# A change to a kernel

A Trainium2 kernel in Tile. Each change is traced through the code before it is run; then its result is given, and at the end why.

## The inputs

From the reference program:

~~~python
D_MODEL = 2048
BATCH = 1
SEQ = 256
DEPTH = 1
CHUNK = 64
CONV_W = 3
D_CONV = D_MODEL
N_HEADS = 16
N_KV_HEADS = 4
HEAD_DIM = 128
GROUP = N_HEADS // N_KV_HEADS
D_ATTN = N_HEADS * HEAD_DIM
D_KV = N_KV_HEADS * HEAD_DIM
IDX_HEADS = 16
IDX_DIM = 64
IDX_W_SCALE = (IDX_HEADS * IDX_DIM) ** -0.5
TOPK_MAX = 256
Q_BLOCK = 128
D_FF = 5632
ALPHA = (2.0 * DEPTH) ** 0.25
BETA = (8.0 * DEPTH) ** -0.25
LN_EPS = 1e-5
N_MOD = 6
_IN_SIZES = (D_CONV, D_CONV, D_CONV,
             D_ATTN, D_KV, D_KV,
             IDX_HEADS * IDX_DIM, IDX_DIM, IDX_HEADS,
             D_MODEL, D_MODEL)
D_IN = sum(_IN_SIZES)
kernel_name = "hybrid_shortconv_dsa_convffn_deepnorm_adaln"
_first_inputs = setup_inputs
_narrow_inputs = setup_inputs
~~~

The reference program's inputs, by name, type and shape:

~~~text
x: float32 [1, 256, 2048]
c: float32 [1, 2048]
w_cond: float32 [1, 2048, 12288]
b_cond: float32 [1, 12288]
w_in: float32 [1, 2048, 14416]
conv_a: float32 [1, 3, 2048]
idx_kn_g: float32 [1, 64]
idx_kn_b: float32 [1, 64]
w_a: float32 [1, 2048, 2048]
w_b: float32 [1, 2048, 2048]
w_o: float32 [1, 2048, 2048]
ln1_g: float32 [1, 2048]
ln1_b: float32 [1, 2048]
w_up: float32 [1, 2048, 11264]
conv_f: float32 [1, 3, 5632]
w_down: float32 [1, 5632, 2048]
ln2_g: float32 [1, 2048]
ln2_b: float32 [1, 2048]
~~~

## The kernel

This version passes the check below. Parts that the changes do not touch are left out, as marked.

~~~python
from contextlib import ExitStack
import numpy as np
import concourse.bass as bass
import concourse.tile as tile
from concourse import mybir
from concourse._compat import with_exitstack
from concourse.masks import make_identity
F32 = mybir.dt.float32
F32R = mybir.dt.float32r
AF = mybir.ActivationFunctionType
ALU = mybir.AluOpType
AX = mybir.AxisListType
P = 128
D = 2048
S = 256
KB = D // P
NT = S // P
G4 = 4
# ... lines 19 to 21 left out
HEADS, KVH, HD = 16, 4, 128
IH, IDIM = 16, 64
TOPK = 64
CHUNK = 64
EPS = 1e-5
ALPHA = 2.0 ** 0.25
LOGIT_SCALE = HD ** -0.5
IDX_SCALE = (IH * IDIM) ** -0.5
NEG = -3.0e38
# ... lines 31 to 40 stand in the diff
    def __init__(self, src, mm, after, width, cond, hold, by_hand):
        self.src, self.mm, self.after, self.width = src, mm, after, width
        self.cond, self.hold, self.by_hand = cond, hold, by_hand
        self.r = self.w = None
class Load:
    def __init__(self, src, width, use):
        self.src, self.width, self.use = src, width, use
@with_exitstack
def hybrid_block(ctx: ExitStack, tc: tile.TileContext, t, out):
    nc = tc.nc
    PSUM = bass.MemoryType.PSUM
    const = ctx.enter_context(tc.tile_pool(name="const", bufs=1))
    wts = ctx.enter_context(tc.tile_pool(name="wts", bufs=1))
    acts = ctx.enter_context(tc.tile_pool(name="acts", bufs=1))
    tmp = ctx.enter_context(tc.tile_pool(name="tmp", bufs=1))
    psum = ctx.enter_context(tc.tile_pool(name="psum", bufs=1, space=PSUM))
    stream = []
    def step(src, mm=None, after=None, width=D, cond=0.0, hold=None, by_hand=False):
        s = Step(src, mm, after, width, cond, hold, by_hand)
        stream.append(s)
        return s
    def do(f, *a):
        stream.append(lambda: f(*a))
    def mark():
        m = object()
        stream.append(m)
        return m
# ... lines 68 to 76 stand in the diff
        return psum.tile([P, 512], F32, tag="at", bufs=3, name=name)
    def raw(src, width=D):
        r = wts.tile([P, D], F32, tag="raw", bufs=LOADS, name="raw")
        nc.sync.dma_start(r[:, :width], src)
        return r
    def upper(s, r):
        n = s.width
        hi = wts.tile([P, D], F32R, tag="hi", bufs=4, name="hi")
        nc.scalar.copy(hi[:, :n], r[:, :n])
        s.r, s.w = r, (hi,)
    def lower(s):
        n, r, (hi,) = s.width, s.r, s.w
# ... lines 89 to 99 stand in the diff
    class Split:
        def __init__(self, name):
# ... lines 102 to 108 stand in the diff
            return x[:, b % 2, 0, :], x[:, b % 2, 1, :]
        def both(self, b):
            return self.pair(b)[:, b % 2].rearrange("p a b -> p (a b)")
    def wstat(ps, w, x, m=P):
        hi, lo = w
        for k in range(KB):
            wh, wl = hi[:, k * m:(k + 1) * m], lo[:, k * m:(k + 1) * m]
            nc.tensor.matmul(ps, wh, x.both(k), start=k == 0, stop=k == KB - 1, skip_group_check=True)
# ... lines 117 to 122 stand in the diff
        hi, lo = w
        for c in range(0, 512, cols):
            y = ps[:, c:c + cols]
            for i in range(G4):
                xh, xl = x.parts(b0 + i)
                o = i * 512 + c
                wh, wl = hi[:, o:o + cols], lo[:, o:o + cols]
                a, z = first and i == 0, last and i == G4 - 1
# ... lines 131 to 188 stand in the diff
    def later_dot():
        return dot(*later.pop(0))
    u = Split("u")
    xt = {}
    def xload(g, a=0, b=G4):
# ... lines 194 to 226 stand in the diff
    dst = qi + [kT, vt] + q + [x for pair in zip(cc, ch) for x in pair]
    assert len(dst) == NSEG
    by_token = [3, *range(8, NSEG)]
    def seg_blocks(ps, w, k, i, n, c, first, last):
        hi, lo = w
        xh, xl = u.parts(k)
        a = slice(i * n + c * P, i * n + (c + 1) * P)
        nc.tensor.matmul(ps, hi[:, a], xh, start=first, stop=False, skip_group_check=True)
        nc.tensor.matmul(ps, hi[:, a], xl, start=False, stop=False, skip_group_check=True)
        nc.tensor.matmul(ps, lo[:, a], xh, start=False, stop=last, skip_group_check=True)
    def seg_tokens(ps, w, k0, k1, n, first=True, last=True):
        hi, lo = w
        for m in range(NT):
            s = slice(m * P, (m + 1) * P)
            for k in range(k0, k1):
                xh, xl = u.parts(k)
                a = slice((k - k0) * n, (k - k0 + 1) * n)
                nc.tensor.matmul(ps[m], xh[:, s], hi[:, a], start=first and k == k0, stop=False)
                nc.tensor.matmul(ps[m], xh[:, s], lo[:, a], start=False, stop=False)
                nc.tensor.matmul(ps[m], xl[:, s], hi[:, a], start=False, stop=last and k == k1 - 1)
    def seg_unit(sg, j, w, ps):
        k0, k1, u0, _, n = SEGS[sg]
# ... lines 249 to 255 left out
    def seg_end(sg, j, ps):
        k0, _, u0, _, n = SEGS[sg]
        x = dst[u0 + j * n // 512]
        for h, p in enumerate(ps):
# ... lines 260 to 264 left out
            if k0 == 0:
                nc.scalar.copy(y, p)
            else:
                nc.vector.tensor_add(y, y, p)
    made = [0]
    def ahead(k):
# ... lines 271 to 344 stand in the diff
            rs = tmp.tile([P, 1], F32, tag="rs", bufs=2, name="rs")
            nc.vector.bn_stats(st, pn[:, :64])
            nc.vector.bn_aggr(mv, st)
# ... lines 348 to 485 stand in the diff
            k0, k1, u0, _, n = SEGS[sg]
            def mm(w, sg=sg, k0=k0, k1=k1, n=n, ps=ps):
                if sg == 5:
                    ps += [bank("s"), bank("s")]
                seg_tokens(ps, w, k0, k1, n, sg == 5, sg == 6)
# ... lines 491 to 499 stand in the diff
        def mm(w, ps=ps):
            ps.append(bank("cb"))
# ... lines 502 to 513 stand in the diff
            def mm(w, g=g):
                if g == 0:
# ... lines 516 to 522 stand in the diff
            if n == 0:
                sg.append(rows_tile("sg"))
# ... lines 525 to 557 stand in the diff
    st = tmp.tile([P, NT, 8, 6], F32, tag="stats", bufs=1, name="st1")
    u2 = Split("u2")
    def gate_rows():
        gm.extend(flat(x)[:, h * 512:(h + 1) * 512] for x in (act("gm"), act("gm")) for h in range(2))
        row_of(mod[:, 2, :], gm)
# ... lines 563 to 566 left out
    def gated_rows(c, n, p, cols=512):
        for h in range(0, 512, cols):
            a = slice(h, h + cols)
            y = v[c][:, n, a]
            nc.vector.tensor_mul(y, gm[c][:, a], p[:, a])
            nc.vector.scalar_tensor_tensor(y, xrs[c][:, n, a], ALPHA, y, op0=ALU.mult, op1=ALU.add)
            for i in range(h, h + cols, 256):
                nc.vector.bn_stats(st[:, n, (c * 512 + i) // 256, :], v[c][:, n, i:i + 256])
    def moments(st, n):
        mv = tmp.tile([P, 2], F32, tag="mv", bufs=2, name="mv")
        rs = tmp.tile([P, 1], F32, tag="rs", bufs=2, name="rs")
        nc.vector.bn_aggr(mv, st[:, n].rearrange("p a b -> p (a b)"))
        rstd(rs, mv[:, 1:2])
        return mv[:, 0:1], rs
    def offset(mean, rs):
# ... lines 582 to 587 stand in the diff
        pm = []
        for g in range(4 if c < 3 else 1):
            def mm(w, g=g, pm=pm):
                if g == 0:
                    pm += [bank("m0"), bank("m1")]
# ... lines 593 to 599 stand in the diff
        nc.vector.tensor_mul(ab[:, 1, :], ln1[:, 1, :], mod[:, 4, :])
        nc.vector.tensor_add(ab[:, 1, :], ab[:, 1, :], mod[:, 3, :])
    do(gains)
    po = pm
    ends = [step(t["w_o"][12 + g]) for g in (1, 2, 3)]
    def normed(n, rs, off, on_act):
# ... lines 606 to 615 left out
        x = tmp.tile([P, G4, P], F32, tag="rl", bufs=3, name="u2")
# ... lines 617 to 628 left out
        hi, lo = w[:, :, 0, n * P:(n + 1) * P], w[:, :, 1, n * P:(n + 1) * P]
# ... lines 630 to 645 left out
        pts = [abank("zT"), abank("zT"), abank("zT"), bank("zT")]
# ... lines 647 to 686 left out
    def output(n):
# ... lines 688 to 691 left out
        for c in range(4):
            y = v[c][:, n, :]
            nc.vector.scalar_tensor_tensor(y, y, rs, ln2[c][:, 1, :], op0=ALU.mult, op1=ALU.add)
            nc.sync.dma_start(out[n * P:(n + 1) * P, c * 512:(c + 1) * 512], y)
    def channel(h, f, f0, hold):
        pa, pg, y = [], [], []
        def mm_a(w):
            pa.append(bank("ha"))
# ... lines 700 to 708 stand in the diff
            if f > 0:
                wstat(pg[0], w, u2)
                return
            hi, lo = w
            for k in range(KB):
                nc.tensor.matmul(pg[0], hi[:, k * P:(k + 1) * P], u2.both(k), start=k == 0, stop=False,
                                 skip_group_check=True)
            for k in range(KB):
                nc.tensor.matmul(pg[0][:, :S], lo[:, k * P:(k + 1) * P], u2.parts(k)[0], start=False,
# ... lines 718 to 726 stand in the diff
            stream.append(up1)
        else:
            step(t["w_up"][NFF + f], mm_g, after_g, cond=0.37, hold=hold)
    def down_rows(c, n, p, half, cols=512):
        for i in range(0, 512, cols):
            a = slice(i, i + cols)
            x = v[c][:, n, a]
            y = tmp.tile([P, 512], F32, tag="rl", bufs=3, name="yd")[:, :cols]
            nc.vector.tensor_mul(y, gf[c][:, a], p[:, a])
            if half == 0:
                nc.vector.scalar_tensor_tensor(x, x, ALPHA, y, op0=ALU.mult, op1=ALU.add)
                continue
            nc.vector.tensor_add(x, x, y)
            for j in range(i, i + cols, 256):
                nc.vector.bn_stats(st2[:, n, (c * 512 + j) // 256, :], v[c][:, n, j:j + 256])
# ... lines 742 to 749 left out
    for half, (f0, f1) in enumerate(((0, FF1), (FF1, NFF))):
# ... lines 751 to 763 left out
        ng = (f1 - f0) // G4
        for c in range(4):
            pm = []
            final = half == 1 and c == 3
            for g in range(ng - 3 if final else ng):
                def mm(w, g=g, pm=pm, h=h, ng=ng):
                    if g == 0:
                        pm += [bank("y0"), bank("y1")]
# ... lines 772 to 779 stand in the diff
                    for n in range(NT):
                        for i, s in enumerate(last):
                            xstat(pm[n], s.w, h, (ng - 3 + i) * G4, n, False, i == 2, 256 if n and i == 2 else 512)
                        if n == 0:
                            down_rows(3, 0, pm[0], 1)
                            output(0)
                    down_rows(3, 1, pm[1], 1, 256)
# ... lines 787 to 832 stand in the diff
                x()
                continue
            while len(begun) < min(used + LOADS, len(loads)):
                begin()
# ... lines 837 to 848 left out
def _layout(a):
    x, w_in = a["x"][0], a["w_in"][0]
    both = np.stack([w_in[:, C_C:C_H].reshape(D, 4, 512), w_in[:, C_H:C_Q].reshape(D, 4, 512)], 2)
    seg = np.concatenate([w_in[:, a:b] for a, b in (
        (C_QI, C_KI), (C_K, C_V), (C_V, C_QI), (C_Q, C_K))] + [both.reshape(D, 2 * D)], 1)
    return {
        "x": x.reshape(NT, P, D).transpose(1, 0, 2),
        "x_t": x.T.reshape(KB // G4, G4, P, S).transpose(0, 2, 1, 3),
# ... lines 857 to 862 stand in the diff
        **{f"w_s{i}": _segment(seg, *g) for i, g in enumerate(SEGS)},
        "conv_a": a["conv_a"][0].reshape(3, KB, P).transpose(2, 1, 0),
        "idx_gb": np.stack([a["idx_kn_g"][0], a["idx_kn_b"][0]], 1),
        "w_a": _rows(a["w_a"][0]),
# ... lines 867 to 891 left out
~~~

## The check

Each version is built for the chip and then run in the instruction-level simulator with its race detector on. The run must end, and the outputs must be finite and agree with the reference within bounds. A version can fail by a data race, a semaphore race, a deadlock, NaN or inf, wrong values, a read of memory that it has not written, or a refusal by the build. The simulator fills memory that was never written with NaN and refuses most reads of bytes that still belong to an earlier tile. Tile gives a tile its slot at its first write; tiles of one tag take their slots in the order in which the code first writes them, while other ready work may be reordered; a deadlock over slots is found when the kernel is built. The race detector takes semaphore waits and drains, with what follows from them, as order. Queue order serves between TensorE's matmuls and transposes, except in the row-tile case below; on another engine it does not order a compute instruction's write after an earlier compute instruction's read, whatever the distance. It also counts as data races, when nothing orders them, two engines on one PSUM bank and 32-partition quadrant, reads included; two matmuls from different row tiles of one tiling mode into one bank and quadrant; and two Pool instructions in which different Q7 cores both read or both write the same 16 partitions, the cores being counted from each operand's start partition. A wait on an engine's compute instruction covers its earlier compute instructions. Most reads of SBUF or PSUM bytes last written under another tensor's name are refused, padding included.

## Change 1, to the kernel above

~~~diff
--- before.py
+++ after.py
@@ -31,10 +31,10 @@
 TAKEN = -3.3e38
 OFF = -1.0e37
 NSEG = 16
-SEGS = ((0, 2, 0, 8, 512), (2, 4, 0, 8, 512), (0, 4, 8, 16, 512), (4, 8, 0, 16, 512),
+SEGS = ((0, 2, 4, 8, 512), (2, 4, 0, 8, 512), (0, 4, 8, 16, 512), (4, 8, 0, 16, 512),
         (8, 16, 0, 8, 256), (8, 12, 8, 16, 512), (12, 16, 8, 16, 512))
 AHEAD = 3
-LOADS = 4
+LOADS = 3
 C_B, C_C, C_H, C_Q, C_K, C_V, C_QI, C_KI, C_GA, C_GB = (
     0, 2048, 4096, 6144, 8192, 8704, 9216, 10240, 10320, 12368)
 class Step:
@@ -68,9 +68,9 @@
     def row(ap, n0, n):
         return bass.AP(tensor=ap.tensor, offset=ap.offset + n0, ap=[[0, P], [1, n]])
     def act(name, dt=F32):
-        return acts.tile([P, G4, S], dt, tag="act", bufs=25, name=name)
+        return acts.tile([P, G4, S], dt, tag="act", bufs=27, name=name)
     def rows_tile(name):
-        return acts.tile([P, NT, 512], F32, tag="act", bufs=25, name=name)
+        return acts.tile([P, NT, 512], F32, tag="act", bufs=27, name=name)
     def bank(name):
         return psum.tile([P, 512], F32, tag="mm", bufs=5, name=name)
     def abank(name):
@@ -89,11 +89,6 @@
         lo = wts.tile([P, D], F32R, tag="lo", bufs=4, name="lo")
         nc.vector.tensor_sub(lo[:, :n], r[:, :n], hi[:, :n].bitcast(F32))
         s.w = hi, lo
-    def parts(s):
-        def use(r):
-            upper(s, r)
-            lower(s)
-        return Load(s.src, s.width, use)
     def split(hi, lo, x):
         nc.scalar.copy(hi, x)
         nc.vector.tensor_sub(lo, x, hi.bitcast(F32))
@@ -102,7 +97,7 @@
             self.name, self.tiles = name, []
         def pair(self, b):
             if b // 2 == len(self.tiles):
-                self.tiles.append(acts.tile([P, 2, 2, S], F32R, tag="act", bufs=25, name=f"{self.name}{b}"))
+                self.tiles.append(acts.tile([P, 2, 2, S], F32R, tag="act", bufs=27, name=f"{self.name}{b}"))
             return self.tiles[b // 2]
         def parts(self, b):
             x = self.pair(b)
@@ -117,6 +112,7 @@
             nc.tensor.matmul(ps[:, :S], wl, x.parts(k)[0], start=False, stop=k == KB - 1, skip_group_check=True)
     def total(dst, ps):
         nc.scalar.copy(dst, ps[:, S:])
+        yield 2
         nc.vector.tensor_add(dst, dst, ps[:, :S])
     def xstat(ps, w, x, b0, n, first=False, last=False, cols=512):
         s = slice(n * P, (n + 1) * P)
@@ -131,58 +127,51 @@
                 nc.tensor.matmul(y, xh[:, s], wh, start=a, stop=False, skip_group_check=True)
                 nc.tensor.matmul(y, xh[:, s], wl, start=False, stop=False, skip_group_check=True)
                 nc.tensor.matmul(y, xl[:, s], wh, start=False, stop=z, skip_group_check=True)
-    def row_of(cols, dst):
-        for g in range(4):
+    def row_of(cols, dst, g0=0):
+        for g, x in enumerate(dst, g0):
             ps = abank("row")
             for i in range(4):
                 k = 4 * g + i
                 nc.tensor.transpose(ps[:, i * P:(i + 1) * P], cols[:, k:k + 1].to_broadcast([P, P]), ident)
-            nc.scalar.copy(dst[g], ps)
+            nc.scalar.copy(x, ps)
     def flat(x):
         return x.rearrange("p a b -> p (a b)")
-    queues = {"attend": [], "conv": []}
-    def beside(queue, work, *a):
-        do(lambda: queues[queue].append(work(*a)))
-    def piece(queue):
-        while queues[queue]:
-            try:
-                next(queues[queue][0])
-                return
-            except StopIteration:
-                queues[queue].pop(0)
-    def drain(queue):
-        while queues[queue]:
-            piece(queue)
+    ends_, sides = [], []
+    def spawn(work, threads=sides):
+        threads.append([work, 1])
+    def beside(work, *a):
+        do(lambda: spawn(work(*a)))
+    def hop(phase):
+        for threads in (ends_, sides):
+            for th in list(threads):
+                if th[1] == phase:
+                    try:
+                        th[1] = next(th[0])
+                    except StopIteration:
+                        threads.remove(th)
+    def drain():
+        while ends_ or sides:
+            for phase in (1, 2, 3):
+                hop(phase)
+    const_mhalf = const.tile([P, 1], F32)
     c_col = const.tile([P, KB], F32)
-    nc.sync.dma_start(c_col, t["c"])
-    nc.scalar.activation(c_col, c_col, AF.Silu)
     ident = const.tile([P, P], F32)
-    make_identity(nc, ident)
     c_b = tmp.tile([P, D], F32, tag="row", name="c_b")
     bcond = const.tile([P, 6, KB], F32)
-    mhalf = const.tile([P, 1], F32)
-    nc.vector.memset(mhalf, -0.5)
     mod = const.tile([P, 6, KB], F32)
     half_sums = const.tile([P, 2, 2], F32)
     conv_a = const.tile([P, KB, 3], F32)
     conv_f = const.tile([P, NFF, 3], F32)
     ln1 = const.tile([P, 2, KB], F32)
     idx_gb = const.tile([P, 2, 2], F32)
-    nc.vector.memset(idx_gb, 0.0)
-    def keep_warm(n):
-        ps = abank("warm")
-        for _ in range(n):
-            nc.tensor.transpose(ps[:, :P], ident, ident)
-    def dot(p, k, halves=False):
+    mhalf = const_mhalf
+    def dot(p, k):
         def use(r):
-            for h in range(2 if halves else 1):
-                a = slice(h * 1024, (h + 1) * 1024) if halves else slice(0, D)
-                nc.vector.scalar_tensor_tensor(
-                    r[:, a], r[:, a], 1.0, c_b[:, a], op0=ALU.mult, op1=ALU.mult,
-                    accum_out=half_sums[:, p, h:h + 1] if halves else mod[:, p, k:k + 1])
+            nc.vector.scalar_tensor_tensor(
+                r, r, 1.0, c_b, op0=ALU.mult, op1=ALU.mult, accum_out=mod[:, p, k:k + 1])
             if p > 1 and k == KB - 1:
                 nc.vector.tensor_add(mod[:, p], mod[:, p], bcond[:, p])
-        return Load(t["w_cond"][p * KB + k], -D if halves else D, use)
+        return Load(t["w_cond"][p * KB + k], D, use)
     later = [(p, k) for p in (2, 3, 4, 5) for k in range(KB)]
     def conditioned(p):
         stream.append(p)
@@ -194,33 +183,29 @@
         if g not in xt:
             xt[g] = act(f"xt{g}")
         nc.sync.dma_start(xt[g][:, a:b], t["x_t"][g][:, a:b])
+    def modulate(k):
+        g, i = divmod(k, G4)
+        hi, lo = u.parts(k)
+        shift, scale = mod[:, 0, k:k + 1], mod[:, 1, k:k + 1]
+        x = xt[g][:, i, :]
+        nc.scalar.activation(hi, x, AF.Identity, scale=scale, bias=shift)
+        if k == 0:
+            nc.vector.tensor_scalar(x, x, scale, shift, op0=ALU.mult, op1=ALU.add)
+            nc.vector.tensor_sub(lo, x, hi.bitcast(F32))
+        else:
+            nc.scalar.activation(x, x, AF.Identity, scale=scale, bias=shift)
+            nc.gpsimd.tensor_sub(lo, x, hi.bitcast(F32))
     def modulated(k):
         g, i = divmod(k, G4)
-        if k == 0:
-            stream.extend([dot(0, 0, True), dot(1, 0, True)])
-        else:
-            if i == 0:
-                do(xload, g)
-            stream.extend([dot(0, k), dot(1, k)])
+        if i == 0:
+            do(xload, g)
+        stream.extend([dot(0, k), dot(1, k)])
+        do(lambda: nc.vector.tensor_add(mod[:, :2, k], mod[:, :2, k], bcond[:, :2, k]))
         def make():
-            hi, lo = u.parts(k)
-            shift, scale = mod[:, 0, k:k + 1], mod[:, 1, k:k + 1]
-            x = xt[g][:, i, :]
-            if k == 0:
-                nc.vector.tensor_scalar_add(bcond[:, 1:3], bcond[:, 1:3], 1.0)
-                nc.vector.tensor_scalar_add(bcond[:, 4:], bcond[:, 4:], 1.0)
-                nc.vector.tensor_add(half_sums[:, :, 0], half_sums[:, :, 0], bcond[:, :2, k])
-                nc.vector.tensor_add(mod[:, :2, k], half_sums[:, :, 0], half_sums[:, :, 1])
-            else:
-                nc.vector.tensor_add(mod[:, :2, k], mod[:, :2, k], bcond[:, :2, k])
-            nc.scalar.activation(hi, x, AF.Identity, scale=scale, bias=shift)
-            if k == 0:
-                nc.vector.tensor_scalar(x, x, scale, shift, op0=ALU.mult, op1=ALU.add)
-                nc.vector.tensor_sub(lo, x, hi.bitcast(F32))
-            else:
-                nc.scalar.activation(x, x, AF.Identity, scale=scale, bias=shift)
-                nc.gpsimd.tensor_sub(lo, x, hi.bitcast(F32))
-        do(make)
+            modulate(k)
+            return
+            yield
+        beside(make)
     qi, kT, q = [act(f"qi{g}") for g in range(2)], act("kT"), [act(f"q{g}") for g in range(4)]
     vt = rows_tile("v")
     cc, ch = [[rows_tile(f"{x}{g}") for g in range(4)] for x in ("cc", "ch")]
@@ -271,74 +256,135 @@
         while made[0] < k:
             modulated(made[0])
             made[0] += 1
-    def segment(sg, to, first=0, each=None, cond=0.0):
+    def segment(sg, to, each=None, cond=0.0):
         k0, k1, u0, u1, n = SEGS[sg]
         num = (u1 - u0) * 512 // n
         start = max(made[0], k1)
         ahead(k1)
-        for j in range(first, num):
+        for j in range(num):
             ps = []
             def mm(w, j=j, ps=ps):
                 ps += [bank("s") for _ in range(n // 256)]
                 seg_unit(sg, j, w, ps)
-            step(t[f"w_s{sg}"][j], mm, lambda j=j, ps=ps: seg_end(sg, j, ps), (k1 - k0) * n, cond)
+            def after(j=j, ps=ps):
+                seg_end(sg, j, ps)
+                return
+                yield
+            step(t[f"w_s{sg}"][j], mm, after, (k1 - k0) * n, cond)
             ahead(start + min(to - start, (to - start) * (j + 2) // num))
             if each:
                 each(j)
-    lead_k, lead_end, _, _, lead_n = SEGS[0]
-    lead = [Step(t["w_s0"][j], None, None, (lead_end - lead_k) * lead_n, 0.0, None, True) for j in range(2)]
     lead_ps = []
-    def lead_mm(k):
-        if k == lead_k:
-            lead_ps.extend([bank("s"), bank("s")] for _ in lead)
-        for s, ps in zip(lead, lead_ps):
-            for c in range(lead_n // P):
-                seg_blocks(ps[c // 2][:, c % 2 * S:(c % 2 + 1) * S], s.w, k, k - lead_k, lead_n, c,
-                           k == lead_k and c % 2 == 0, k == lead_end - 1)
+    def lead_mm(k, w):
+        hi, lo = w
+        for j in range(4):
+            if k == 0:
+                lead_ps.append([(bank if 2 * j + i < 5 else abank)("lead") for i in range(2)])
+            ps = lead_ps[j]
+            a = slice(j * 512, (j + 1) * 512)
+            if j in by_token:
+                seg_tokens(ps, (hi[:, a], lo[:, a]), k, k + 1, 512, k == 0, k == 1)
+                continue
+            for c in range(4):
+                seg_blocks(ps[c // 2][:, c % 2 * S:(c % 2 + 1) * S], w, k, j, 512, c,
+                           k == 0 and c % 2 == 0, k == 1)
+    def lead_split(r, w, j):
+        a = slice(j * 512, (j + 1) * 512)
+        nc.scalar.copy(w[0][:, a], r[:, a])
+        nc.vector.tensor_sub(w[1][:, a], r[:, a], w[0][:, a].bitcast(F32))
+    def first():
+        nc.sync.dma_start(c_col, t["c"])
+        nc.scalar.activation(c_col, c_col, AF.Silu)
+        make_identity(nc, ident)
+        nc.vector.memset(mhalf, -0.5)
+        nc.vector.memset(idx_gb, 0.0)
+        cond = [flat(act("cond")) for _ in range(4)]
+        for i in range(3):
+            nc.sync.dma_start(cond[i], t["w_c0"][i // 2][:, i % 2 * 1024:(i % 2 + 1) * 1024])
+        xload(0, 0, 1)
+        r = wts.tile([P, D], F32, tag="raw", bufs=LOADS, name="raw")
+        nc.sync.dma_start(r[:, :512], t["w_l"][0][:, :512])
+        nc.sync.dma_start(cond[3], t["w_c0"][1][:, 1024:])
+        nc.sync.dma_start(bcond, t["b_cond"])
+        for j in range(1, 4):
+            nc.sync.dma_start(r[:, j * 512:(j + 1) * 512], t["w_l"][0][:, j * 512:(j + 1) * 512])
+        nxt = [[flat(act("cond")) for _ in range(2)] for _ in range(2)]
+        for p in range(2):
+            for h in range(2):
+                nc.sync.dma_start(nxt[p][h], t["w_cond"][p * KB + 1][:, h * 1024:(h + 1) * 1024])
+        xload(0, 1, G4)
+        q = wts.tile([P, D], F32, tag="raw", bufs=LOADS, name="raw")
+        nc.sync.dma_start(q, t["w_l"][1])
+        ps = abank("cond")
+        for i in range(4):
+            for k in range(8 * (i % 2), 8 * (i % 2) + 8):
+                nc.tensor.matmul(ps[:, i // 2:i // 2 + 1], cond[i][:, k % 8 * P:(k % 8 + 1) * P], c_col[:, k:k + 1],
+                                 start=k == 0, stop=k == KB - 1, skip_group_check=True)
+            if i < 3:
+                for g in ((0,), (1,), (2, 3))[i]:
+                    row_of(c_col, [c_b[:, g * 512:(g + 1) * 512]], g)
+        w = [[wts.tile([P, D], F32R, tag=x, bufs=4, name=x) for x in ("hi", "lo")] for _ in range(2)]
+        nc.vector.tensor_scalar_add(bcond[:, 1:3], bcond[:, 1:3], 1.0)
+        nc.vector.tensor_scalar_add(bcond[:, 4:], bcond[:, 4:], 1.0)
+        lead_split(r, w[0], 0)
+        nc.vector.tensor_add(mod[:, :2, 0], ps[:, :2], bcond[:, :2, 0])
+        modulate(0)
+        for j in range(1, 4):
+            lead_split(r, w[0], j)
+        lead_mm(0, w[0])
+        for p in range(2):
+            for h in range(2):
+                nc.vector.scalar_tensor_tensor(
+                    nxt[p][h], nxt[p][h], 1.0, c_b[:, h * 1024:(h + 1) * 1024], op0=ALU.mult, op1=ALU.mult,
+                    accum_out=half_sums[:, p, h:h + 1])
+        nc.vector.tensor_add(half_sums[:, :, 0], half_sums[:, :, 0], bcond[:, :2, 1])
+        nc.vector.tensor_add(mod[:, :2, 1], half_sums[:, :, 0], half_sums[:, :, 1])
+        modulate(1)
+        made[0] = 2
+        for j in range(4):
+            lead_split(q, w[1], j)
+        lead_mm(1, w[1])
+    def lead_ends():
+        for j in range(4):
+            for h in range(2):
+                nc.scalar.copy(flat(dst[j])[:, h * 512:(h + 1) * 512], lead_ps[j][h])
     def constants():
         nc.sync.dma_start(conv_a, t["conv_a"])
         nc.sync.dma_start(conv_f, t["conv_f"])
         nc.sync.dma_start(ln1, t["ln1_cols"])
         for j in range(2):
             nc.sync.dma_start(idx_gb[64 * j:64 * j + 64, j, :], t["idx_gb"])
-    do(row_of, c_col, [c_b[:, g * 512:(g + 1) * 512] for g in range(4)])
-    do(keep_warm, 40)
-    do(xload, 0, 0, 1)
-    do(lambda: nc.sync.dma_start(bcond, t["b_cond"]))
-    ahead(1)
-    stream.extend(parts(s) for s in lead)
-    do(lead_mm, lead_k)
-    do(keep_warm, 20)
-    do(xload, 0, 1, G4)
-    ahead(2)
-    do(lead_mm, lead_k + 1)
-    for j in range(2):
-        do(lambda j=j: seg_end(0, j, lead_ps[j]))
-    segment(0, 4, 2)
+    do(first)
+    made[0] = 2
+    stream.extend(["split", "split"])
+    do(lead_ends)
+    segment(0, 4)
     segment(1, 5)
     do(constants)
     segment(2, 8)
     def conv3(dst, x, w):
-        nc.scalar.activation(dst, x, AF.Copy, scale=w[:, 2:3])
         for j in (1, 2):
             nc.vector.scalar_tensor_tensor(
                 dst[:, j:], x[:, :S - j], w[:, 2 - j:3 - j], dst[:, j:], op0=ALU.mult, op1=ALU.add)
     def t1k(name):
-        return tmp.tile([P, S], F32, tag="t1k", bufs=4, name=name)
+        return tmp.tile([P, S], F32, tag="t1k", bufs=5, name=name)
     off = []
     def rstd(dst, var):
         nc.vector.tensor_scalar_add(dst, var, EPS)
         nc.gpsimd.tensor_tensor(dst, dst, mhalf, op=ALU.pow)
     def indexer():
+        yield 3
         zz = tmp.tile([P, NT, 2, P], F32, tag="rl", bufs=3, name="zz")
         nc.vector.memset(zz, 0.0)
         kiT = tmp.tile([P, 2, S], F32, tag="kiT", name="kiT")
         wi = tmp.tile([P, NT, IH], F32, tag="wi", name="wi")
         ps = abank("kwT")
+        for n in range(NT):
+            nc.tensor.transpose(ps[:, n * 256:n * 256 + 80], kw[:80, n * P:(n + 1) * P], ident[:80, :80])
+        yield 1
         mvs, rss = [], []
         for n in range(NT):
             pn = ps[:, n * 256:n * 256 + 80]
-            nc.tensor.transpose(pn, kw[:80, n * P:(n + 1) * P], ident[:80, :80])
             nc.scalar.activation(wi[:, n, :], pn[:, 64:80], AF.Copy, scale=IDX_SCALE)
             st = tmp.tile([P, 6], F32, tag="st6", bufs=2, name="st")
             mv = tmp.tile([P, 2], F32, tag="mv", bufs=2, name="mv")
@@ -348,138 +394,165 @@
             rstd(rs, mv[:, 1:2])
             mvs.append(mv)
             rss.append(rs)
-        yield
+        yield 2
         for n in range(NT):
             for j in range(2):
                 nc.vector.tensor_scalar(
                     zz[:, n, j, 64 * j:64 * j + 64], ps[:, n * 256:n * 256 + 64], mvs[n][:, 0:1], rss[n],
                     op0=ALU.subtract, op1=ALU.mult)
-        yield
+        yield 1
+        yield 3
         pz = abank("kiT")
         for j in range(2):
             for n in range(NT):
                 a = slice(j * S + n * P, j * S + (n + 1) * P)
                 nc.tensor.transpose(pz[:, a], zz[:, n, j, :], ident)
+        yield 1
+        for j in range(2):
             nc.vector.tensor_scalar(
                 kiT[:, j, :], pz[:, j * S:(j + 1) * S], idx_gb[:, j, 0:1], idx_gb[:, j, 1:2],
                 op0=ALU.mult, op1=ALU.add)
-        yield
+        while not scored[0]:
+            yield 1
+        yield 3
         for n in range(NT):
             nk = (n + 1) * P
             per = 512 // nk
             sc = tmp.tile([P, S], F32, tag="sc", bufs=2, name="sc")[:, :nk]
-            for h0 in range(0, IH, per):
-                ps = abank("dots")
-                for i in range(per):
+            for h0 in range(0, IH, 2 * per):
+                pd = []
+                for h1 in (h0, h0 + per):
+                    pd.append(abank("dots"))
+                    for i in range(per):
+                        h = h1 + i
+                        nc.tensor.matmul(
+                            pd[-1][:, i * nk:(i + 1) * nk], qi[h // 8][:, h // 2 % 4, n * P:(n + 1) * P],
+                            kiT[:, h % 2, :nk], start=True, stop=True)
+                yield 1
+                rls = []
+                for ps in pd:
+                    rls.append(tmp.tile([P, 512], F32, tag="rl", bufs=3, name="rl"))
+                    nc.scalar.activation(rls[-1], ps, AF.Relu)
+                yield 2
+                for i in range(2 * per):
                     h = h0 + i
-                    nc.tensor.matmul(
-                        ps[:, i * nk:(i + 1) * nk], qi[h // 8][:, h // 2 % 4, n * P:(n + 1) * P],
-                        kiT[:, h % 2, :nk], start=True, stop=True)
-                rl = tmp.tile([P, 512], F32, tag="rl", bufs=3, name="rl")
-                nc.scalar.activation(rl, ps, AF.Relu)
-                for i in range(per):
-                    h = h0 + i
-                    r = rl[:, i * nk:(i + 1) * nk]
+                    r = rls[i // per][:, i % per * nk:(i % per + 1) * nk]
                     if h == 0:
                         nc.vector.tensor_scalar_mul(sc, r, wi[:, n, 0:1])
                     else:
                         nc.vector.scalar_tensor_tensor(
                             sc, r, wi[:, n, h:h + 1], sc, op0=ALU.mult, op1=ALU.add)
-                if h0 // per % 2:
-                    yield
+                yield 3
+            scores.append(sc)
+        for n in range(NT):
+            nk = (n + 1) * P
+            sc = scores[n]
+            yield 2
             nc.vector.memset(sc[:CHUNK, nk - CHUNK:], NEG)
             m8 = tmp.tile([P, 8], F32, tag="m8", bufs=2, name="m8")
             for i in range(TOPK // 8):
                 nc.vector.max(m8, sc)
                 nc.vector.match_replace(sc, m8, sc, TAKEN)
-                if i % (4 if n == 0 else 2) == 1:
-                    yield
+                if i % (3 if n == 0 else 2) == 1:
+                    yield 2
             nc.vector.tensor_scalar(sc, sc, TAKEN, OFF, op0=ALU.not_equal, op1=ALU.mult)
             off.append(sc)
-    o = []
-    def attend(g):
-        og = act(f"o{g}")
-        def logits(n):
-            nk = (n + 1) * P
-            per = 512 // nk
-            lg = flat(act("lg"))[:, :4 * nk].rearrange("p (a b) -> p a b", a=4)
-            for h0 in range(0, 4, per):
-                ps = abank("lg")
-                for i in range(per):
-                    nc.tensor.matmul(
-                        ps[:, i * nk:(i + 1) * nk], q[g][:, h0 + i, n * P:(n + 1) * P],
-                        kT[:, g, :nk], start=True, stop=True)
-                nc.vector.scalar_tensor_tensor(
-                    lg[:, h0:h0 + per, :], ps.rearrange("p (a b) -> p a b", a=per), LOGIT_SCALE,
-                    off[n][:, None, :].to_broadcast([P, per, nk]), op0=ALU.mult, op1=ALU.add)
-            mx = tmp.tile([P, 4], F32, tag="mx", bufs=2, name="mx")
-            nc.vector.tensor_reduce(mx, lg, axis=AX.X, op=ALU.max, negate=True)
-            sm = tmp.tile([P, 4], F32, tag="sm", bufs=2, name="sm")
+    scored, scores, o, o_done = [0], [], [], []
+    def attend(g, n):
+        nk = (n + 1) * P
+        per = 512 // nk
+        if n == 0:
+            o.append(act(f"o{g}"))
+        yield 3
+        lg = flat(act("lg"))[:, :4 * nk].rearrange("p (a b) -> p a b", a=4)
+        pl = []
+        for h0 in range(0, 4, per):
+            pl.append(abank("lg"))
+            for i in range(per):
+                nc.tensor.matmul(
+                    pl[-1][:, i * nk:(i + 1) * nk], q[g][:, h0 + i, n * P:(n + 1) * P],
+                    kT[:, g, :nk], start=True, stop=True)
+        yield 1
+        for ps, h0 in zip(pl, range(0, 4, per)):
+            nc.vector.scalar_tensor_tensor(
+                lg[:, h0:h0 + per, :], ps.rearrange("p (a b) -> p a b", a=per), LOGIT_SCALE,
+                off[n][:, None, :].to_broadcast([P, per, nk]), op0=ALU.mult, op1=ALU.add)
+        mx = tmp.tile([P, 4], F32, tag="mx", bufs=2, name="mx")
+        nc.vector.tensor_reduce(mx, lg, axis=AX.X, op=ALU.max, negate=True)
+        yield 2
+        sm = tmp.tile([P, 4], F32, tag="sm", bufs=2, name="sm")
+        for i in range(4):
+            nc.scalar.activation(lg[:, i, :], lg[:, i, :], AF.Exp, bias=mx[:, i:i + 1],
+                                 accum_out=sm[:, i:i + 1])
+        yield 1
+        nc.vector.reciprocal(sm, sm)
+        for i in range(4):
+            nc.vector.tensor_scalar_mul(lg[:, i, :], lg[:, i, :], sm[:, i:i + 1])
+        yield 3
+        pt = []
+        for k in range(n + 1):
+            pt.append(abank("pT"))
             for i in range(4):
-                nc.scalar.activation(lg[:, i, :], lg[:, i, :], AF.Exp, bias=mx[:, i:i + 1],
-                                     accum_out=sm[:, i:i + 1])
-            return lg, sm
-        def weights(lg, sm):
-            nc.vector.reciprocal(sm, sm)
-            for i in range(4):
-                nc.vector.tensor_scalar_mul(lg[:, i, :], lg[:, i, :], sm[:, i:i + 1])
-        def turned(lg, n):
-            pTs = []
-            for k in range(n + 1):
-                ps = abank("pT")
-                for i in range(4):
-                    nc.tensor.transpose(ps[:, i * P:(i + 1) * P], lg[:, i, k * P:(k + 1) * P], ident)
-                pT = tmp.tile([P, 512], F32, tag="rl", bufs=3, name="pT")
-                nc.scalar.copy(pT, ps)
-                pTs.append(pT)
-            return pTs
-        def values(pTs, n):
-            po = abank("o")
-            for k, pT in enumerate(pTs):
-                nc.tensor.matmul(po, vt[:, k, g * P:(g + 1) * P], pT, start=k == 0, stop=k == n)
-            nc.scalar.copy(og[:, :, n * P:(n + 1) * P], po.rearrange("p (a b) -> p a b", a=4))
-        a = logits(0)
-        yield
-        weights(*a)
-        b = logits(1)
-        yield
-        pTs = turned(a[0], 0)
-        weights(*b)
-        yield
-        values(pTs, 0)
-        pTs = turned(b[0], 1)
-        yield
-        values(pTs, 1)
-        o.append(og)
-        yield
+                nc.tensor.transpose(pt[-1][:, i * P:(i + 1) * P], lg[:, i, k * P:(k + 1) * P], ident)
+        yield 1
+        pTs = []
+        for ps in pt:
+            pTs.append(tmp.tile([P, 512], F32, tag="rl", bufs=3, name="pT"))
+            nc.scalar.copy(pTs[-1], ps)
+        yield 3
+        po = abank("o")
+        for k, pT in enumerate(pTs):
+            nc.tensor.matmul(po, vt[:, k, g * P:(g + 1) * P], pT, start=k == 0, stop=k == n)
+        yield 1
+        nc.scalar.copy(o[g][:, :, n * P:(n + 1) * P], po.rearrange("p (a b) -> p a b", a=4))
+        if n == NT - 1:
+            o_done.append(g)
+    def attention():
+        while len(off) < NT:
+            yield 1
+        for g in range(KVH):
+            for n in range(NT):
+                spawn(attend(g, n))
+                for _ in range(3):
+                    yield 1
     segment(3, 16)
     kws = []
     def kw_mm(w):
         kws.append(bank("kw"))
         wstat(kws[0][:80], w, u, 80)
-    kw = tmp.tile([P, S], F32, tag="kw", name="kw")
+    kw = t1k("kw")
     step(t["w_ki"], kw_mm, lambda: total(kw[:80], kws[0][:80]), KB * 80)
     def meanwhile(j):
+        if j == 0:
+            beside(indexer)
+            beside(attention)
         if j == 3:
-            beside("attend", indexer)
-            for g in range(4):
-                beside("attend", attend, g)
-    segment(4, 16, 0, meanwhile, 0.1)
+            do(lambda: ends_.append([qi_there(), 1]))
+    def qi_there():
+        scored[0] = 1
+        return
+        yield
+    segment(4, 16, meanwhile)
     cv = []
     def convolve(g):
         nc.vector.tensor_mul(flat(cc[g]), flat(cc[g]), flat(ch[g]))
         cv.append(act(f"cv{g}"))
-        yield
+        yield 1
         for h in range(2):
-            pt = abank("pz")
+            yield 3
+            pt = bank("pz")
             for i in range(2):
                 for n in range(NT):
                     c = (2 * h + i) * P
                     nc.tensor.transpose(pt[:, i * S + n * P:i * S + (n + 1) * P], cc[g][:, n, c:c + P], ident)
+            yield 1
             for i in range(2):
-                b = 4 * g + 2 * h + i
-                conv3(cv[g][:, 2 * h + i, :], pt[:, i * S:(i + 1) * S], conv_a[:, b, :])
-            yield
+                nc.scalar.activation(cv[g][:, 2 * h + i, :], pt[:, i * S:(i + 1) * S], AF.Copy,
+                                     scale=conv_a[:, 4 * g + 2 * h + i, 2:3])
+            yield 2
+            for i in range(2):
+                conv3(cv[g][:, 2 * h + i, :], pt[:, i * S:(i + 1) * S], conv_a[:, 4 * g + 2 * h + i, :])
+            yield 1
     for j in range(8, NSEG):
         ps = []
         for sg in (5, 6):
@@ -491,9 +564,11 @@
             def after(j=j, ps=ps):
                 for n in range(NT):
                     nc.vector.tensor_add(dst[j][:, n, :], dst[j][:, n, :], ps[n])
-            step(t[f"w_s{sg}"][j - u0], mm, after if sg == 6 else None, cond=0.1)
-        if j % 2:
-            beside("conv", convolve, (j - 8) // 2)
+                if j % 2:
+                    spawn(convolve((j - 8) // 2))
+                return
+                yield
+            step(t[f"w_s{sg}"][j - u0], mm, after if sg == 6 else None)
     ya = Split("ya")
     for j in range(KB):
         ps = []
@@ -502,12 +577,14 @@
             wstat(ps[0], w, u)
         def after(j=j, ps=ps):
             y, b = cv[j // 4][:, j % 4, :], t1k("b")
-            total(b, ps[0])
+            yield from total(b, ps[0])
             nc.vector.tensor_mul(y, y, b)
-            split(*ya.parts(j), y)
-        step(t["w_in"][j], mm, after, cond=0.3)
-    do(drain, "conv")
-    do(drain, "attend")
+            yield 1
+            hi, lo = ya.parts(j)
+            nc.scalar.copy(hi, y)
+            yield 2
+            nc.vector.tensor_sub(lo, y, hi.bitcast(F32))
+        step(t["w_in"][j], mm, after, cond=0.1)
     def columns(name, w, c, x, each):
         ps = []
         for g in range(4):
@@ -516,7 +593,12 @@
                     ps.extend([bank(name), bank(name)])
                 for n in range(NT):
                     xstat(ps[n], w, x, g * G4, n, g == 0, g == 3)
-            step(t[w][c * 4 + g], mm, (lambda: [each(n, ps[n]) for n in range(NT)]) if g == 3 else None, cond=0.6)
+            def after():
+                for n in range(NT):
+                    each(n, ps[n])
+                return
+                yield
+            step(t[w][c * 4 + g], mm, after if g == 3 else None, cond=0.75)
     def gated(c, x, gate, w, m):
         sg = []
         def gate_row(n, ps):
@@ -525,33 +607,47 @@
                 m.append(rows_tile("ma"))
             nc.scalar.activation(sg[0][:, n, :], ps, AF.Sigmoid)
         columns("g", "w_g", gate * 4 + c, u, gate_row)
-        columns("m", w, c, x, lambda n, ps: nc.vector.tensor_mul(m[-1][:, n, :], ps, sg[0][:, n, :]))
+        def product(n, ps):
+            nc.vector.tensor_mul(m[-1][:, n, :], ps, sg[0][:, n, :])
+            if n == NT - 1 and gate:
+                spawn(merged(c))
+        columns("m", w, c, x, product)
     ma, mb = [], []
-    for c in range(4):
-        gated(c, ya, 0, "w_a", ma)
     yb = Split("yb")
-    for k in range(KB):
-        do(lambda k=k: split(*yb.parts(k), o[k // 4][:, k % 4, :]))
+    def split_o():
+        for k in range(KB):
+            if k % 2 == 0:
+                while ready_o() <= k // 4:
+                    yield 1
+            split(*yb.parts(k), o[k // 4][:, k % 4, :])
+            if k % 2:
+                yield 2
+    def ready_o():
+        return len(o_done)
     mg = Split("mg")
     def merged(c):
         m = mb[c]
         for n in range(NT):
             nc.vector.tensor_add(m[:, n, :], m[:, n, :], ma[c][:, n, :])
-        yield
+        yield 3
+        pts = [abank("mT"), abank("mT")]
         for h in range(2):
-            pt = abank("mT")
             for i in range(2):
                 for n in range(NT):
                     b = (2 * h + i) * P
-                    nc.tensor.transpose(pt[:, i * S + n * P:i * S + (n + 1) * P], m[:, n, b:b + P], ident)
+                    nc.tensor.transpose(pts[h][:, i * S + n * P:i * S + (n + 1) * P], m[:, n, b:b + P], ident)
+        yield 1
+        for h in range(2):
             w = mg.pair(c * 4 + 2 * h)
-            pt = pt.rearrange("p (a b) -> p a b", a=2)
+            pt = pts[h].rearrange("p (a b) -> p a b", a=2)
             nc.scalar.copy(w[:, :, 0, :], pt)
             nc.vector.tensor_sub(w[:, :, 1, :], pt, w[:, :, 0, :].bitcast(F32))
-        yield
+    for c in range(4):
+        gated(c, ya, 0, "w_a", ma)
+        if c == 1:
+            beside(split_o)
     for c in range(4):
         gated(c, yb, 1, "w_b", mb)
-        beside("conv", merged, c)
     conditioned(2)
     gm, v, xrs = [], [], []
     ab = const.tile([P, 2, KB], F32)
@@ -582,6 +678,10 @@
         off = tmp.tile([P, 1], F32, tag="nmr", bufs=2, name="nmr")
         nc.vector.scalar_tensor_tensor(off, mean, -1.0, rs, op0=ALU.mult, op1=ALU.mult)
         return off
+    def rows_after(f, c, pm, *a):
+        for n in range(NT):
+            f(c, n, pm[n], *a)
+            yield 2
     do(gate_rows)
     for c in range(4):
         do(residual, c)
@@ -593,7 +693,7 @@
                 for n in range(NT):
                     xstat(pm[n], w, mg, g * G4, n, g == 0, g == 3)
             step(t["w_o"][c * 4 + g], mm,
-                 (lambda c=c, pm=pm: [gated_rows(c, n, pm[n]) for n in range(NT)]) if g == 3 else None, cond=0.3)
+                 (lambda c=c, pm=pm: rows_after(gated_rows, c, pm)) if g == 3 else None, cond=0.3)
     conditioned(4)
     def gains():
         nc.vector.tensor_mul(ab[:, 0, :], ln1[:, 0, :], mod[:, 4, :])
@@ -700,9 +800,13 @@
             wstat(pa[0], w, u2)
         def after_a():
             x = t1k("ha")
-            total(x, pa[0])
+            yield from total(x, pa[0])
+            yield 1
             y.append(t1k("hy"))
+            nc.scalar.activation(y[0], x, AF.Copy, scale=conv_f[:, f, 2:3])
+            yield 2
             conv3(y[0], x, conv_f[:, f, :])
+            yield 1
             nc.scalar.activation(y[0], y[0], AF.Gelu_apprx_tanh)
         def mm_g(w):
             pg.append(bank("hg"))
@@ -718,9 +822,15 @@
                                  stop=k == KB - 1, skip_group_check=True)
         def after_g():
             b = t1k("b")
-            total(b, pg[0])
+            yield from total(b, pg[0])
+            yield 1
+            yield 2
             nc.vector.tensor_mul(y[0], y[0], b)
-            split(*h.parts(f - f0), y[0])
+            yield 1
+            hi, lo = h.parts(f - f0)
+            nc.scalar.copy(hi, y[0])
+            yield 2
+            nc.vector.tensor_sub(lo, y[0], hi.bitcast(F32))
         step(t["w_up"][f], mm_a, after_a, cond=0.37, hold=hold if f else None)
         if f == 0:
             up1.mm, up1.after, up1.cond = mm_g, after_g, 0.0
@@ -772,8 +882,7 @@
                     for n in range(NT):
                         xstat(pm[n], w, h, g * G4, n, g == 0, g == ng - 1)
                 step(t["w_down"][c * (NFF // G4) + f0 // G4 + g], mm,
-                     (lambda c=c, pm=pm, half=half: [down_rows(c, n, pm[n], half) for n in range(NT)])
-                     if g == ng - 1 else None)
+                     (lambda c=c, pm=pm, half=half: rows_after(down_rows, c, pm, half)) if g == ng - 1 else None)
             if final:
                 last = [step(t["w_down"][c * (NFF // G4) + f0 // G4 + g]) for g in range(ng - 3, ng)]
                 def finish(pm=pm, h=h, ng=ng):
@@ -787,46 +896,50 @@
                     output(1)
                 do(finish)
     steps = [s for s in stream if isinstance(s, Step)]
-    order, passed, prepared, at, credit = [], set(), 0, 0, 0.0
+    order, passed, at, credit = [], set(), 0, 0.0
+    split_to = {upper: 0, lower: 0}
+    def split_next(part, to):
+        while split_to[part] < min(to, len(steps)):
+            x = steps[split_to[part]]
+            if x.hold and x.hold not in passed:
+                return
+            if not x.by_hand:
+                order.append(Load(x.src, x.width, lambda r, x=x: upper(x, r)) if part is upper
+                             else lambda x=x: lower(x))
+            split_to[part] += 1
     for s in stream:
-        if not isinstance(s, Step):
-            if isinstance(s, int):
-                while later and later[0][0] <= s:
+        if isinstance(s, int):
+            while later and later[0][0] <= s:
+                order.append(later_dot())
+        elif s == "split":
+            split_next(upper, split_to[upper] + 1)
+            split_next(lower, split_to[upper])
+        elif not isinstance(s, Step):
+            if isinstance(s, Load) or callable(s):
+                order.append(s)
+            else:
+                passed.add(s)
+        else:
+            at += 1
+            order.append(lambda: hop(1))
+            split_next(upper, at + AHEAD)
+            split_next(lower, min(at + AHEAD - 1, split_to[upper]))
+            if later:
+                credit += s.cond
+                if credit >= 1.0:
+                    credit -= 1.0
                     order.append(later_dot())
-            elif not isinstance(s, Load) and not callable(s):
-                passed.add(s)
-            else:
-                order.append(s)
-            continue
-        at += 1
-        while prepared < min(at + AHEAD, len(steps)):
-            x = steps[prepared]
-            if x.hold and x.hold not in passed:
-                break
-            if not x.by_hand:
-                order.append(parts(x))
-            prepared += 1
-        order.append(lambda: [piece(x) for x in queues])
-        if later:
-            credit += s.cond
-            if credit >= 1.0:
-                credit -= 1.0
-                order.append(later_dot())
-        if s.mm:
-            order.append(lambda s=s: s.mm(s.w))
-        if s.after:
-            order.append(s.after)
+            if s.mm:
+                order.append(lambda s=s: s.mm(s.w))
+            order.append(lambda: hop(2))
+            order.append(lambda: hop(3))
+            if s.after:
+                order.append(lambda s=s: spawn(s.after(), ends_))
     loads = [x for x in order if isinstance(x, Load)]
     begun, used = [], 0
     def begin():
         x = loads[len(begun)]
-        if x.width > 0:
-            begun.append(raw(x.src, x.width))
-        else:
-            r = wts.tile([P, D], F32, tag="raw", bufs=LOADS, name="raw")
-            for a in (slice(0, 1024), slice(1024, D)):
-                nc.sync.dma_start(r[:, a], x.src[:, a])
-            begun.append(r)
+        begun.append(raw(x.src, x.width))
     with tc.manual_schedule():
         for x in order:
             if not isinstance(x, Load):
@@ -857,6 +970,9 @@
         "c": a["c"].reshape(KB, P).T,
         "w_cond": a["w_cond"][0].T.reshape(6 * KB, P, D),
         "b_cond": a["b_cond"][0].reshape(6, KB, P).transpose(2, 0, 1),
+        "w_c0": np.stack([a["w_cond"][0][:, p * D:p * D + P].reshape(KB, P, P).transpose(1, 0, 2).reshape(P, D)
+                          for p in range(2)]),
+        "w_l": seg[:2 * P, :D].reshape(2, P, D),
         "w_in": _columns(w_in[:, :C_C]),
         "w_g": _rows(w_in[:, C_GA:]),
         "w_ki": w_in[:, C_KI:C_KI + 80].reshape(KB, P, 80).transpose(1, 0, 2).reshape(P, KB * 80),
~~~

### Trace

1. The hunks in order.
- `SEGS[0]` covers units 4..8, `LOADS` is 3, and tag "act" goes from 25 to 27 slots.
- `parts` goes, and `total` becomes a generator.
- `row_of` gets `g0`. The queues become `ends_`/`sides` threads with phases 1, 2, 3 (`spawn`, `hop`).
- Constant setup moves into `first`, `modulate` is split out, and `lead_mm` takes all 8 PSUM banks.
- `conv3` loses its first activation, and `t1k` has 5 slots, with `kw` among them.
- The indexer, attention, convolution, merge and row updates become phased threads.
- `yb` is now filled by `split_o`, started inside the `w_a` phase.
- The driver emits `upper` and `lower` separately. `_layout` adds `w_c0` and `w_l`.

2. Space. An "act" tile is 4*256*4 = 4 KiB, so two more add 8 KiB. A "raw" tile is 8 KiB and one goes. The extra `t1k` slot (1 KiB) replaces the `kw` tag (1 KiB). The growth is nil.

3. `first`, operands. `w_c0[p]` holds [input row in block, block k, output column]. The matmul of `cond[i][:, k % 8 * P:...]` with `c_col[:, k:k+1]` therefore gives column 0 for i=0,1 and column 1 for i=2,3. Does the second start harm column 0? It clears written bits, not data (the Trainium skill's PSUM page), and column 0 is finished by then. `bcond` gets its +1 before `mod[:, :2, 0]` is formed. `mhalf`, `ident` and `idx_gb` are written here before any reader. This closes.

4. `lead_mm` banks. Indices 0..4 use tag "mm" and 5..7 use tag "at". Before that, "cond" holds one "at" bank while four "row" tiles pass through the other two, each released by its `nc.scalar.copy(x, ps)`. A free-slot pool serves this. At k=0, c=0 starts the bank and c=1 finds clear bits and overwrites. At k=1 nothing starts. `dst[3]` is `vt`, by token, with one bank per m. `w_l` = `seg[:2*P, :D]` is units 0..3, and `SEGS[0]` supplies 4..7. This closes.

5. Does `LOADS = 3` starve? `upper` of load u is emitted, and its `lower` may come one step later. A DMA for load u+3 may be emitted while u is still live, and then waits for a release. `lower(u)` needs only its loaded raw, its `hi` and a `lo` slot whose matmul was emitted earlier. Dots between them rotate the other two slots. No printed line makes `lower(u)` depend on the waiting DMA. No cycle is found here.

6. Order of the indexer. Number the steps from segment 4, j=0 as step 0. `kw` is complete at hop(2) of step 0, and the indexer transposes it at hop(3) of step 1. `qi` is complete at hop(1) of step 4, where `qi_there` sits behind `seg_end` in `ends_`. Scoring takes six rounds, to about step 10. Selection ends about step 19. `q[3]` is complete at hop(1) of step 16, so `attend`, from step 20, reads finished tiles. The eight `attend` threads start at steps 20, 23, ..., 41, and the last ends at 46.

7. PSUM in attention. At hop(3) of the fourth step of one thread, its `po` takes one "at" bank while the next thread's logits take at most two. Three slots suffice.

8. Feed-forward threads. `after_a` runs the Gelu at hop(1) of the third following step, and `after_g` multiplies at hop(2) of that step, so they are ordered. The last `h` part is written at hop(2) of the third step after its channel. The half's boundaries are in lines left out, so this distance is not settled here.

9. Tag "act" around `split_o`. Steps 16..31 are the convolution segments, 32..47 are `w_in`, 48..55 are `gated(0, ya)`, 56..63 are `gated(1, ya)`, 64..71 are c=2 and 72..79 are c=3. `beside(split_o)` stands after step 63. Do 27 slots hold everything alive?
- `u`: 8 tiles, needed by `columns("g", ..., u, ...)` of the later `gated(c, yb, 1, ...)`.
- `ya`: 8 tiles, needed in full by every `columns("m", w, c, x, ...)` up to step 79.
- `ma`: 2 tiles once `product` for c=1 runs at hop(1) of step 64.
- `o`: 4 tiles, all done by step 46, so `while ready_o() <= k // 4` never waits.

That makes 22 before `yb`. `q`, `kT`, `vt`, `cv` and `lg` have been released.

10. `yb` trip by trip. Pair 0 (k=0,1) is written at hop(1) of step 64 and pair 1 at hop(2), then o0 is free: 16+2+2+3 = 23. Pair 2 at step 65 gives 24. Pair 3 at 66 frees o1, giving 24. Pair 4 at 67 gives 25. At hop(1) of step 68 `gate_row` for c=2 writes a new `sg`, giving 26. Pair 5 at hop(2) makes 27 while o2 is read, then 26. Pair 6 at 69 gives 16+2+1+7+1 = 27, all slots taken. Pair 7 (k=14) at hop(2) of step 70 is the 28th, because `o[3]` is still needed for k=14 and 15.

11. Can any of the 27 be released without pair 7?
- `o[3]` is released only after `split(*yb.parts(15), ...)`, whose destination is pair 7 itself.
- `sg` is released by `product` for c=2 at step 72. That writes `ma[2]`, an "act" tile whose first write comes after pair 7's and which needs a slot itself.
- `ya` needs the matmuls to step 79, whose later weights come from `nc.scalar.copy(hi...)` behind the blocked copy on the ScalarE queue, whose written order `tc.manual_schedule()` keeps.
- `u`, `ma` and the seven `yb` pairs have readers only in the second `gated` loop or in `merged`, later still.

Could the product be moved ahead of pair 7? First writes within one tag keep code order, so `ma[2]` cannot take a slot first, and none is free for it anyway. The wait closes on itself.

12. Was this so before? There `yb` was split after all four `gated(c, ya, ...)`, with `ya` released: u 8 + ma 4 + o 4 + yb 8 = 24 of 25. The new overlap keeps `ya` alive and adds only two slots, so the counts agree with the passing constant.

13. Weighing. The lead banks, the flags, the deferred `lower` and the attention order close. The feed-forward distance stays open in left-out lines, but it would matter only at run time. The 28th live tile in a 27-slot tag is certain on any order that keeps first writes of the tag in code order. It is met when the schedule is built. The forecast is a slot deadlock at the first write of the last `yb` pair.

Verdict before the run: it deadlocks (chance of passing: 7 in 100).

### Result

The version deadlocked.

~~~text
DeadlockException: Deadlock detected!
Tile yb14_5420 (needed by I-5421, InstTensorCopy from kernel.py::93) is waiting for a slot of tag 'act' of pool 'acts' (bufs=27); all of that tag's slots are held by ma_4747, ma_5015, o3_4124, sg_5308, u0_204, u10_1385, u12_1616, u14_1773, u2_392, u4_743, u6_973, u8_1156, ya0_3817, ya10_4401, ya12_4514, ya14_4606, ya2_3938, ya4_4056, ya6_4176, ya8_4286, yb0_5151, yb10_5347, yb12_5385, yb2_5191, yb4_5229, yb6_5264, yb8_5303.
Tile raw_5425 (needed by I-5426, InstDMACopy from kernel.py::80) is waiting for a slot of tag 'raw' (without tag= or offset=, a tile's tag is its name) of pool 'wts' (bufs=3); all of that tag's slots are held by raw_5352, raw_5358, raw_5390.
If the tiles on a line above must be live at the same time, raise bufs= for their tag or give some of them another tag.
  line 1005, in kernel: nc = build({n: v.shape for n, v in arrays.items()})
  line 999, in build: with tile.TileContext(nc, schedule_with_timeline_sim=True) as tc:
~~~

## Trying a fix

Steps 9 to 11 found this fault. `yb14_5420` is the 28th tile of tag 'act' (bufs=27), whose holders include eight `ya`, eight `u`, seven `yb`, `o3_4124` and `sg_5308`. The line `if c == 1:` starts `split_o` while `ya` is still needed; starting after c=3 frees `ya`.

~~~diff
--- before.py
+++ after.py
@@ -645,5 +645,5 @@
     for c in range(4):
         gated(c, ya, 0, "w_a", ma)
-        if c == 1:
+        if c == 3:
             beside(split_o)
     for c in range(4):
~~~

Pairs 0 and 1 are now written in step 80, after the last `ya` matmul, and pair 7 at hop(2) of step 86, before the matmul of step 87 reads blocks 12 to 15. Live at pair 7: 8 `u`, 4 `ma`, 1 `o`, 8 `yb`, 1 `sg`, or 22. The later merge loop peaks near 25. No space is added. The main risk is a hidden fault in left-out lines, such as held weight splits needing a fourth `raw` slot. Chance of passing: 77 in 100.

The patched version passed the check.

The run confirms that all `yb` pairs find slots; the patched version was not run on a chip. The patch cures the fault for the check with the slot counts unchanged. It gives up the overlap of `split_o` with the `w_a` phase of c=2, and puts the thread beside the `w_b` phase. The forecast's fear of a fourth `raw` slot rested on left-out lines, and no such fault showed.

## Why change 1 failed

The deciding rule is the check's: tiles of one tag are first written in code order. A slot whose release needs the waiting write, or a later first write of that tag, therefore cannot come free.

Before the change the order of the lines protected this place: the `yb` splits stood after all four `gated(c, ya, ...)`, so every reader of `ya` came before the first write of `yb`, and `ya` could leave.

On a chip. The build stops while the instructions are being ordered, so no program exists and nothing reaches a chip.

The trace in hindsight. The trace's verdict was right, and steps 9 to 11 decided it.

Step 11 is false in "`u`, `ma` and the seven `yb` pairs have readers only in the second `gated` loop or in `merged`": `columns("g", "w_g", gate * 4 + c, u, gate_row)` also reads `u` in the first loop, at c=3. The cycle stands.

Step 12 is false in "u 8 + ma 4 + o 4 + yb 8 = 24": by the releases that step 10 itself counts, one `o` tile is left at the last pair, so the count there is 8 + 4 + 1 + 8 = 21. The fullest points of that stretch came earlier, at the first write of `ma` for c=2 and again at that of `sg` for c=3, with `u` 8, `ya` 8, `ma` 3, `o` 4 and `sg` 1, which is 24 of 25. At the product for c=3 every reader of `ya` already stands before it in the code.

Step 5's `raw` wait does appear in the failing build, likely as a consequence; the patched version passed with `LOADS = 3`. Step 8 left the feed-forward distance open because it rests on left-out lines; the pass of the patched version shows no fault there.

To carry over. When a change starts filling one set of tiles before the readers of another set in the same tag have finished, count the live tiles at each first write. Check whether any holder's release needs that write or a later first write of the tag, directly or, where `tc.manual_schedule()` keeps the written order, through work queued behind the waiting instruction on its engine.
